# Feed-forward chunk sizes, the first layer norm's staging tile and step schedule, and the evacuation of a chunk's last up group

A Trainium2 kernel in Tile, reviewed for correctness before it was run.

## The reference

~~~python
import jax, jax.numpy as jnp
from jax import lax
import numpy as np
D_MODEL = 2048
BATCH = 1
SEQ = 256
DEPTH = 1
DEC_BATCH = 8
DEC_SEQ = 4
PAST_LEN = 2048
PAGE_SIZE = 128
D_CONV = D_MODEL // 2
CONV_A_WIDTH = 3
N_HEADS = 8
HEAD_DIM = 128
D_GDN = N_HEADS * HEAD_DIM
GDN_CONV_WIDTH = 4
CHUNK = 64
D_FF = 4 * D_MODEL
ALPHA = (2 * DEPTH) ** 0.25
BETA_INIT = (8 * DEPTH) ** -0.25
LN_EPS = 1e-5
NORM_EPS = 1e-6
SPLITS = (D_CONV, D_CONV, D_CONV, D_GDN, D_GDN, D_GDN, D_GDN, N_HEADS, N_HEADS, D_MODEL, D_MODEL)
D_PROJ = sum(SPLITS)
kernel_name = 'hybrid_shortconv_gdn_deepnorm_step'
def layer_norm(x, g, b):
    xf = x.astype(jnp.float32)
    mu = jnp.mean(xf, -1, keepdims=True)
    var = jnp.mean(jnp.square(xf - mu), -1, keepdims=True)
    return ((xf - mu) * lax.rsqrt(var + LN_EPS) * g.astype(jnp.float32) + b.astype(jnp.float32)).astype(x.dtype)
def l2norm(x):
    xf = x.astype(jnp.float32)
    return xf * lax.rsqrt(jnp.sum(xf * xf, -1, keepdims=True) + NORM_EPS)
def causal_depthwise_conv(u, buf, w):
    K = w.shape[0]
    L = u.shape[1]
    full = jnp.concatenate([buf.astype(u.dtype), u], axis=1)
    out = sum(full[:, j:j + L] * w[j] for j in range(K))
    return out, full[:, -(K - 1):]
def gated_delta_rule(q, k, v, g, beta, S0):
    Bsz, L, H, DK = q.shape
    DV = v.shape[-1]
    C = min(CHUNK, L)
    Lp = -(-L // C) * C
    pad = Lp - L
    if pad:
        padf = lambda a: jnp.pad(a, [(0, 0), (0, pad)] + [(0, 0)] * (a.ndim - 2))
        q, k, v, g, beta = padf(q), padf(k), padf(v), padf(g), padf(beta)
    N = Lp // C
    def chunks(a):
        return a.reshape(Bsz, N, C, H, -1).transpose(1, 0, 3, 2, 4)
    qc = chunks(q * (DK ** -0.5))
    kc = chunks(k)
    vc = chunks(v)
    gc = chunks(g[..., None])[..., 0]
    bc = chunks(beta[..., None])
    gcum = jnp.cumsum(gc, axis=-1)
    idx = jnp.arange(C)
    causal = idx[:, None] >= idx[None, :]
    strict = idx[:, None] > idx[None, :]
    diff = gcum[..., :, None] - gcum[..., None, :]
    decay = jnp.where(causal, jnp.exp(jnp.where(causal, diff, 0.0)), 0.0)
    kb = kc * bc
    M = jnp.where(strict, jnp.einsum('nbhid,nbhjd->nbhij', kb, kc) * decay, 0.0)
    eye = jnp.eye(C, dtype=jnp.float32)
    T = lax.linalg.triangular_solve(eye + M, jnp.broadcast_to(eye, M.shape),
                                    left_side=True, lower=True, unit_diagonal=True)
    u = T @ (vc * bc)
    w = T @ (kb * jnp.exp(gcum)[..., None])
    attn = jnp.einsum('nbhid,nbhjd->nbhij', qc, kc) * decay
    glast = gcum[..., -1:]
    kdec = kc * jnp.exp(glast - gcum)[..., None]
    qdec = qc * jnp.exp(gcum)[..., None]
    def step(S, xs):
        qd, kd, u_c, w_c, a_c, gl = xs
        v_new = u_c - w_c @ S
        o = qd @ S + a_c @ v_new
        S = S * jnp.exp(gl)[..., None] + jnp.einsum('bhcd,bhce->bhde', kd, v_new)
        return S, o
    S, o = lax.scan(step, S0, (qdec, kdec, u, w, attn, glast))
    o = o.transpose(1, 0, 3, 2, 4).reshape(Bsz, Lp, H, DV)[:, :L]
    return o, S
def hybrid_layer(x, conv_a_buf, gdn_buf, S0, w_in, conv_a_w, gdn_conv_w, a_log, dt_bias, gdn_norm_w,
                 w_a_out, w_b_out, w_o, ln1_g, ln1_b, w_up, w_down, ln2_g, ln2_b):
    Bsz, L, _ = x.shape
    proj = x @ w_in
    split_points = np.cumsum(SPLITS)[:-1].tolist()
    gB, gC, h, q, k, v, z, b_logit, a_logit, m_a, m_b = jnp.split(proj, split_points, axis=-1)
    conv_out, new_conv_a = causal_depthwise_conv(gC * h, conv_a_buf, conv_a_w)
    y_a = (gB * conv_out) @ w_a_out
    qkv, new_gdn_buf = causal_depthwise_conv(jnp.concatenate([q, k, v], -1), gdn_buf, gdn_conv_w)
    q, k, v = jnp.split(jax.nn.silu(qkv), 3, axis=-1)
    hs = (Bsz, L, N_HEADS, HEAD_DIM)
    qh = l2norm(q.reshape(hs))
    kh = l2norm(k.reshape(hs))
    vh = v.reshape(hs).astype(jnp.float32)
    beta = jax.nn.sigmoid(b_logit.astype(jnp.float32))
    g = -jnp.exp(a_log.astype(jnp.float32)) * jax.nn.softplus(a_logit.astype(jnp.float32) + dt_bias.astype(jnp.float32))
    o, S = gated_delta_rule(qh, kh, vh, g, beta, S0.astype(jnp.float32))
    o = o * lax.rsqrt(jnp.mean(o * o, -1, keepdims=True) + NORM_EPS) * gdn_norm_w.astype(jnp.float32)
    o = o * jax.nn.silu(z.reshape(hs).astype(jnp.float32))
    y_b = o.reshape(Bsz, L, D_GDN).astype(x.dtype) @ w_b_out
    merged = jax.nn.sigmoid(m_a) * y_a + jax.nn.sigmoid(m_b) * y_b
    x = layer_norm(ALPHA * x + merged @ w_o, ln1_g, ln1_b)
    hid = jnp.square(jax.nn.relu(x @ w_up))
    x = layer_norm(ALPHA * x + hid @ w_down, ln2_g, ln2_b)
    return x, new_conv_a, new_gdn_buf, S.astype(S0.dtype)
def run_trunk(x, st_conv_a, st_gdn_conv, st_gdn, w_in, conv_a_w, gdn_conv_w, a_log, dt_bias, gdn_norm_w,
              w_a_out, w_b_out, w_o, ln1_g, ln1_b, w_up, w_down, ln2_g, ln2_b):
    ca, cg, sg = [], [], []
    for l in range(DEPTH):
        x, c1, c2, s = hybrid_layer(x, st_conv_a[l], st_gdn_conv[l], st_gdn[l], w_in[l], conv_a_w[l], gdn_conv_w[l],
                                    a_log[l], dt_bias[l], gdn_norm_w[l], w_a_out[l], w_b_out[l], w_o[l],
                                    ln1_g[l], ln1_b[l], w_up[l], w_down[l], ln2_g[l], ln2_b[l])
        ca.append(c1)
        cg.append(c2)
        sg.append(s)
    return x, jnp.stack(ca), jnp.stack(cg), jnp.stack(sg)
def setup_inputs(seed: int = 0) -> dict:
    key = jax.random.key(seed)
    ks = jax.random.split(key, 24)
    f32 = jnp.float32
    nrm = lambda k, shape, s: jax.random.normal(k, shape, f32) * s
    col_scale = jnp.concatenate([
        jnp.ones((2 * D_CONV,), f32), jnp.full((D_CONV,), BETA_INIT, f32),
        jnp.ones((2 * D_GDN,), f32), jnp.full((D_GDN,), BETA_INIT, f32),
        jnp.ones((D_GDN + 2 * N_HEADS + 2 * D_MODEL,), f32)])
    dt = jnp.exp(jax.random.uniform(ks[5], (DEPTH, N_HEADS), f32, np.log(1e-3), np.log(1e-1)))
    return {
        'x_prompt': nrm(ks[0], (BATCH, SEQ, D_MODEL), 1.0),
        'x_sample': nrm(ks[1], (DEC_BATCH, DEC_SEQ, D_MODEL), 1.0),
        'state_conv_a': nrm(ks[2], (DEPTH, DEC_BATCH, CONV_A_WIDTH - 1, D_CONV), 1.0),
        'state_gdn_conv': nrm(ks[3], (DEPTH, DEC_BATCH, GDN_CONV_WIDTH - 1, 3 * D_GDN), 1.0),
        'state_gdn': nrm(ks[4], (DEPTH, DEC_BATCH, N_HEADS, HEAD_DIM, HEAD_DIM), 0.1),
        'w_in': nrm(ks[6], (DEPTH, D_MODEL, D_PROJ), D_MODEL ** -0.5) * col_scale,
        'conv_a_w': nrm(ks[7], (DEPTH, CONV_A_WIDTH, D_CONV), CONV_A_WIDTH ** -0.5),
        'gdn_conv_w': nrm(ks[8], (DEPTH, GDN_CONV_WIDTH, 3 * D_GDN), GDN_CONV_WIDTH ** -0.5),
        'a_log': jnp.log(jax.random.uniform(ks[9], (DEPTH, N_HEADS), f32, 1.0, 16.0)),
        'dt_bias': dt + jnp.log(-jnp.expm1(-dt)),
        'gdn_norm_w': 1.0 + nrm(ks[10], (DEPTH, HEAD_DIM), 0.02),
        'w_a_out': nrm(ks[11], (DEPTH, D_CONV, D_MODEL), BETA_INIT * D_CONV ** -0.5),
        'w_b_out': nrm(ks[12], (DEPTH, D_GDN, D_MODEL), BETA_INIT * D_GDN ** -0.5),
        'w_o': nrm(ks[13], (DEPTH, D_MODEL, D_MODEL), BETA_INIT * D_MODEL ** -0.5),
        'ln1_g': 1.0 + nrm(ks[14], (DEPTH, D_MODEL), 0.02),
        'ln1_b': nrm(ks[15], (DEPTH, D_MODEL), 0.02),
        'w_up': nrm(ks[16], (DEPTH, D_MODEL, D_FF), BETA_INIT * D_MODEL ** -0.5),
        'w_down': nrm(ks[17], (DEPTH, D_FF, D_MODEL), BETA_INIT * D_FF ** -0.5),
        'ln2_g': 1.0 + nrm(ks[18], (DEPTH, D_MODEL), 0.02),
        'ln2_b': nrm(ks[19], (DEPTH, D_MODEL), 0.02),
    }
def reference(x_prompt, x_sample, state_conv_a, state_gdn_conv, state_gdn, w_in, conv_a_w, gdn_conv_w, a_log,
              dt_bias, gdn_norm_w, w_a_out, w_b_out, w_o, ln1_g, ln1_b, w_up, w_down, ln2_g, ln2_b):
    bp = x_prompt.shape[0]
    dtp = x_prompt.dtype
    z_conv_a = jnp.zeros((DEPTH, bp, CONV_A_WIDTH - 1, D_CONV), dtp)
    z_gdn_conv = jnp.zeros((DEPTH, bp, GDN_CONV_WIDTH - 1, 3 * D_GDN), dtp)
    z_gdn = jnp.zeros((DEPTH, bp, N_HEADS, HEAD_DIM, HEAD_DIM), dtp)
    y_prompt, new_conv_a_prompt, new_gdn_conv_prompt, new_gdn_prompt = run_trunk(
        x_prompt, z_conv_a, z_gdn_conv, z_gdn, w_in, conv_a_w, gdn_conv_w, a_log, dt_bias, gdn_norm_w,
        w_a_out, w_b_out, w_o, ln1_g, ln1_b, w_up, w_down, ln2_g, ln2_b)
    y_sample, new_conv_a_sample, new_gdn_conv_sample, new_gdn_sample = run_trunk(
        x_sample, state_conv_a, state_gdn_conv, state_gdn, w_in, conv_a_w, gdn_conv_w, a_log, dt_bias, gdn_norm_w,
        w_a_out, w_b_out, w_o, ln1_g, ln1_b, w_up, w_down, ln2_g, ln2_b)
    return (y_prompt, y_sample, new_conv_a_prompt, new_gdn_conv_prompt, new_gdn_prompt,
            new_conv_a_sample, new_gdn_conv_sample, new_gdn_sample)
_drawn_inputs = setup_inputs
def setup_inputs(seed=0):
    import zlib
    import numpy as np
    out = dict(_drawn_inputs(seed))
    spreads = {}
    factors = {'gdn_norm_w': 32.5, 'ln1_g': 7.372, 'ln1_b': 7.294, 'ln2_g': 8.091, 'ln2_b': 8.28}
    for name, (base, spread) in spreads.items():
        noise = np.random.default_rng([zlib.crc32(name.encode()), seed]).standard_normal(out[name].shape)
        drawn = base * np.exp(spread * noise) if base else spread * noise
        out[name] = __import__('jax').numpy.asarray(drawn.astype(out[name].dtype))
    for name, factor in factors.items():
        out[name] = (out[name] * factor).astype(out[name].dtype)
    return out
~~~

## The kernel before

This version passed the check below.

Parts that the change does not touch are left out, as marked.

~~~python
from contextlib import ExitStack
import numpy as np
import concourse.bass as bass
import concourse.tile as tile
from concourse import mybir
from concourse._compat import with_exitstack
F32 = mybir.dt.float32
F32R = mybir.dt.float32r
I32 = mybir.dt.int32
AF = mybir.ActivationFunctionType
ALU = mybir.AluOpType
PSUM = bass.MemoryType.PSUM
P = 128
D = 2048
NP_ = 256
NS = 32
NT = NP_ + NS
NX = NT + 2
XP = NT + 32
NW = NT + 12
KT = D // P
H = 8
DFF = 8192
ALPHA = 2.0 ** 0.25
LN_EPS = 1e-5
NORM_EPS = 1e-6
INV_D = 1.0 / D
C_GB, C_GC, C_H, C_Q, C_K, C_V, C_Z, C_BA, C_MA, C_MB = (
    0, 1024, 2048, 3072, 4096, 5120, 6144, 7168, 7184, 9232)
GW = 256
KB = 4
AHEAD = 3
CHUNKS = (6, 6, 6, 6, 8)
LAST = len(CHUNKS) - 1
def _constants():
    k = np.arange(P)[:, None]
    m = np.arange(P)[None, :]
    f = {}
    f["ident"] = k == m
    f["lcum"] = (k <= m) & (k // 64 == m // 64)
    f["lrem"] = (k > m) & (k // 64 == m // 64)
    f["ones"] = np.ones((P, P))
    f["hm"] = k // 64 == m // 64
    i = np.arange(64)[None, :]
    f["lc"] = (k % 64) <= i
    f["mbias"] = np.where((k % 64) <= i, 0.0, -1e30)
    f["mask8"] = (k % 64) // 8 == i // 8
    f["m8"] = (k % 32) // 8 == i[:, 0:32] // 8
    f["i8"] = k % 8 == np.arange(8)[None, :]
    f["i8u"] = k % 8 < np.arange(8)[None, :]
    f["bo8"] = k // 8 == m // 8
    ks = k - 96
    mt = m % 32
    inb = (ks >= 0) & (ks // 4 == mt // 4)
    f["lcums"] = inb & (ks <= mt)
    f["lrems"] = inb & (ks > mt)
    f["lsp"] = ks == mt
    same = k // 4 == m // 4
    f["l4"] = same & (k <= m)
    f["mbias4"] = np.where(same & (k <= m), 0.0, -1e30)
    f["mask1s"] = same & (k % 2 == 0) & (m == k + 1)
    f["sel"] = (k // 32) == (np.arange(8)[None, :] % 4)
    f["bm3"] = (ks >= 0) & (ks // 4 == np.arange(8)[None, :])
# ... lines 64 to 72 left out
    late = ("sel96", "rowhi", "rowlo")
    for n, a in [(n, a) for n, a in f.items() if n not in early + late] + [(n, f[n]) for n in early + late]:
        if n in (early[0], late[0]):
            offs["early" if n == early[0] else "late"] = o
        a = np.broadcast_to(np.asarray(a, np.float32), (P, a.shape[1]))
        offs[n] = (o, o + a.shape[1])
# ... lines 79 to 93 left out
CF, CF_AT, CI, CI_AT = _constants()
@with_exitstack
def hybrid_kernel(ctx: ExitStack, tc: tile.TileContext, A):
    nc = tc.nc
    ctx.enter_context(tc.manual_schedule())
    def pool(name, bufs=1, **kw):
        return ctx.enter_context(tc.tile_pool(name=name, bufs=bufs, **kw))
# ... lines 101 to 104 left out
    mid_cm = tc.tile_pool(name="mid", bufs=1)
# ... lines 106 to 112 left out
    def gtile():
        n = nm("g")
        return gp.tile([P, 512], F32, tag="g", name=n)
    def bc(ap, n):
        sh = list(ap.shape)
        return ap.unsqueeze(len(sh)).to_broadcast(sh + [n])
    def bmid(ap, n):
        sh = list(ap.shape)
        return ap.unsqueeze(1).to_broadcast([sh[0], n] + sh[1:])
    act, dve, pe, gps, sp = nc.scalar, nc.vector, nc.tensor, nc.gpsimd, nc.sync
    def tt(out, a, b, op):
        dve.tensor_tensor(out=out, in0=a, in1=b, op=op)
    def stt(out, a, s, b, o0, o1):
        dve.scalar_tensor_tensor(out=out, in0=a, scalar=s, in1=b, op0=o0, op1=o1)
    MUL, ADD, SUB, MIN, MAX = ALU.mult, ALU.add, ALU.subtract, ALU.min, ALU.max
# ... lines 128 to 136 left out
    fill = []
    def at(i, f):
        due.setdefault(i, []).append(f)
    def load(i, steps=(), between=()):
# ... lines 141 to 143 left out
        t = wp.tile([P, KB, GW], F32, tag="raw", name=nm("raw"))
# ... lines 145 to 154 left out
    def split_hi(i, step=KB):
        if i < len(blocks):
            his[i] = wp.tile([P, KB, GW], F32R, tag="hi", name=nm("hi"))
            for k in range(0, KB, step):
                act.copy(his[i][:, k:k + step], raw[i][:, k:k + step])
    def split_lo(i, step=KB):
        if i < len(blocks):
            los[i] = wp.tile([P, KB, GW], F32R, tag="lo", name=nm("lo"))
            r = raw[i] if blocks[i][0].get("by_token") else raw.pop(i)
            for k in range(0, KB, step):
                tt(los[i][:, k:k + step], r[:, k:k + step], his[i][:, k:k + step], SUB)
    def by_line(ap):
        n = ap.shape[-1]
        if n % 48 == 12:
            return ap.rearrange("p (b a c) -> p a b c", a=3, c=4)
        if n % 48:
            return ap.rearrange("p (b a c) -> p a b c", a=4, c=4)
        return bass.AP(ap.tensor, ap.offset + 44, [tuple(ap.ap[0]), (-4, 12), (48, n // 48), (1, 4)])
    def stream(out, w, x, **kw):
        if x.shape[-1] % 4 == 0:
            out, x = by_line(out), by_line(x)
        pe.matmul(out, w, x, **kw)
    def matmuls(i):
# ... lines 178 to 181 left out
        if first:
            for m in members:
                m["ps"] = acp.tile([P, 2, 512], F32, tag="acc", name=nm("acc"))
# ... lines 185 to 207 left out
    NE, NL = CF_AT["early"], CF_AT["late"]
    cf = cp.tile([P, NE], F32, name="cf")
    ci = cp.tile([P, CI.shape[1]], I32, name="ci")
    ao0 = ap_.tile([P, 2, H, NT], F32, tag="ao", name="ao0").rearrange("p a h t -> p (a h t)")
# ... lines 212 to 223 left out
    xp.tile([P, 24], F32, tag="turn", name="turn")
    def wide(pl, tag, name, dt=F32R):
        return pl.tile([P, KT, XP], dt, tag=tag, name=name)[:, :, 0:NT]
    xh = wide(xp, "XH", "xh")
    xl = wide(xp, "XL", "xl")
    hw = mid.tile([P, 24, 28], F32, name="hw")
    hwa = mid.tile([P, 8, 19], F32, name="hwa")
    lnp = cp.tile([P, 33 + 56], F32, name="lnp")[:, 0:33]
    wbar = ao0[:, NL - NE:NL - NE + 16 * KT].rearrange("p (k c) -> p k c", c=16)
    arow = cp.tile([P, 2, 8], F32, name="arow")
    epsc = cp.tile([P, 3], F32, name="epsc")
    hmr, bo8 = (cp.tile([P, P], F32R, name=n) for n in ("hmr", "bo8"))
    stBA = mid.tile([P, 32, 32], F32, name="stBA")
# ... lines 237 to 240 left out
    def conv_evac(sec, G, p):
        def piece(t):
# ... lines 243 to 245 left out
            def f(ps):
# ... lines 247 to 257 left out
                act.copy(stB[:, ti, :].rearrange("p (g j) -> p g j", j=3),
                         pad[:, 256:319].rearrange("p (g s) -> p g s", s=7)[:, :, 0:3])
            def f2(ps):
                cv = tl["cv"]
                cs = cv[:, 259:315].rearrange("p (b s) -> p b s", s=7)[:, :, 0:4]
# ... lines 263 to 292 left out
    def h_evac(p):
        def f(ps):
            hs = gd["pool"].tile([P, 2, NT], F32, tag="hs", name=nm("hs"))
# ... lines 296 to 298 left out
    def gc_evac(p):
        def f(ps):
# ... lines 301 to 306 left out
            for t in range(2):
                sm = pc[:, t, 258:306].rearrange("p (b s) -> p b s", s=6)
                act.copy(sm[:, :, 0:2], hwa[:, 2 * p + t, 0:16].rearrange("p (b j) -> p b j", j=2))
                tt(sm[:, :, 2:6], ps[:, t, NP_:NT].rearrange("p (b s) -> p b s", s=4),
                   hs[:, t, NP_:NT].rearrange("p (b s) -> p b s", s=4), MUL)
        def f2(ps):
            pc, cc = gd["pc"], gd["cc"]
            for t in range(2):
                ti = 2 * p + t
                c = cc[:, t, 0:304]
                act.mul(c, pc[:, t, 0:304], hwa[:, ti, 16:17])
                for j in range(1, 3):
                    stt(c, pc[:, t, j:j + 304], hwa[:, ti, 16 + j:17 + j], c, MUL, ADD)
                act.copy(stA[:, ti, :].rearrange("p (g j) -> p g j", j=2),
                         pc[:, t, 256:310].rearrange("p (g s) -> p g s", s=6)[:, :, 0:2])
        return [f, f2]
    def gb_evac(p):
        def f(ps):
# ... lines 325 to 330 left out
        return [f]
    mark["conv"] = len(blocks)
    for p in range(4):
        add_group(w_in, C_H + GW * p, 0, KT, acts_x, h_evac(p))
        add_group(w_in, C_GC + GW * p, 0, KT, acts_x, gc_evac(p))
        add_group(w_in, C_GB + GW * p, 0, KT, acts_x, gb_evac(p))
    def z_evac(p):
        def f(ps):
            sz = gd["pool"].tile([P, 2, NT], F32, tag="hs", name=nm("sz"))
            act.activation(sz, ps[:, :, 0:NT], AF.Silu)
            o = gd["ao"][:, 1, 2 * p:2 * p + 2, :]
            stt(o, sz, lnp[:, 32:33], o, MUL, MUL)
        idle = lambda ps: None
        return [idle, idle, f] if p == 2 else [f]
    mark["z"] = len(blocks)
    for p in range(4):
        add_group(w_in, C_Z + GW * p, 0, KT, acts_x, z_evac(p))
    mark["merge"] = len(blocks)
    def sig_evac(ps):
        sg = ph["pool"].tile([P, 2, NT], F32, tag="sg", name=nm("sg"), bufs=2)
        act.activation(sg, ps[:, :, 0:NT], AF.Sigmoid)
        ph["sg"] = sg
    def ya_evac(p):
        def f(ps):
            tt(ph["mg"][:, 2 * p:2 * p + 2, :], ps[:, :, 0:NT], ph["sg"], MUL)
        return [f]
    def yb_evac(p):
        def f(ps):
            if p == 0:
                ph["mh"] = wide(ph["pool"], "R1", "mh")
                ph["ml"] = wide(ph["pool"], "R2", "ml")
            s = slice(2 * p, 2 * p + 2)
            t = ph["pool"].tile([P, 2, NT], F32, tag="yt", name=nm("yt"), bufs=2)
            tt(t, ps[:, :, 0:NT], ph["sg"], MUL)
            tt(t, t, ph["mg"][:, s, :], ADD)
            act.copy(ph["mh"][:, s, :], t)
            tt(ph["ml"][:, s, :], t, ph["mh"][:, s, :], SUB)
        return [f]
    for p in range(8):
# ... lines 370 to 374 left out
    def wo_evac(p):
        q = slice(2 * p, 2 * p + 2)
        def resid(ps):
            pl = ph["pool"]
            if p == 0:
                ph["dl"] = pl.tile([P, KT, XP], F32R, tag="R3", name="dl")
                ph["dh"] = pl.tile([P, KT, XP], F32R, tag="R4", name="dh")
                t = ap_.tile([P, 2, H, NT], F32, tag="ao", name="lns").rearrange("p a h t -> p (a h) t")
                ph["qa"], ph["da"], ph["c"] = t[:, 0:2], t[:, 2:4], t[:, 4]
                ph["ln"] = [t[:, 5 + u] for u in range(4)]
                dh, dl = ph["dh"], ph["dl"]
                gbc = lnp[:, 0:32].rearrange("p (a k) -> p k a", a=2)
                act.copy(hmr, ones)
                for u in (dh, dl):
                    gps.memset(u[:, :, NX:NW].bitcast(F32), 0.0)
                act.copy(dh[:, :, NT:NX], gbc)
                tt(dl[:, :, NT:NX], gbc, dh[:, :, NT:NX], SUB)
            ph["s"] = pl.tile([P, 2, NT], F32, tag="yt", name=nm("s"), bufs=2)
            dd = ph["s"]
            stt(dd, xh[:, q, :], ALPHA, ps[:, :, 0:NT], MUL, ADD)
            stt(dd, xl[:, q, :], ALPHA, dd, MUL, ADD)
            if p:
                tt(dd, dd, bmid(ph["c"], 2), SUB)
        def centre(ps):
            tt(ph["c"], ph["s"][:, 0, :], ph["s"][:, 1, :], ADD)
            ph["chl"] = high_low(ph["c"], "sg")
        def shift(ps):
            cps = gtile()
            dd = ph["s"]
            row_sums(cps[:, 0:NT], ph["chl"])
            act.mul(ph["c"], cps[:, 0:NT], 1.0 / 256)
            tt(dd, dd, bmid(ph["c"], 2), SUB)
        def scaled(ps):
            dd, qa, da = ph["s"], ph["qa"], ph["da"]
            sd = ph["pool"].tile([P, 2, NT], F32, tag="sg", name=nm("sd"), bufs=2)
            for u in range(2):
                k = 2 * p + u
                dve.tensor_scalar(out=sd[:, u, :], in0=dd[:, u, :], scalar1=lnp[:, k:k + 1], scalar2=None, op0=MUL)
            act.copy(ph["dh"][:, q, 0:NT], sd)
            tt(ph["dl"][:, q, 0:NT], sd, ph["dh"][:, q, 0:NT], SUB)
        def sums(ps):
            dd, qa, da = ph["s"], ph["qa"], ph["da"]
# ... lines 417 to 419 left out
            else:
                s2 = ph["pool"].tile([P, 2, NT], F32, tag="sg", name=nm("sq"), bufs=2)
# ... lines 422 to 429 left out
        if p == 0:
            return [resid, centre, lambda ps: None, shift, both(scaled, sums)]
        if p < 7:
            return [resid, both(scaled, sums)]
        return [both(resid, scaled, sums), halve, lambda ps: None, lambda ps: None, norms]
    def high_low(src, tag):
        t = ph["pool"].tile([P, 2, NT], F32R, tag=tag, name=nm("hl"), bufs=2)
        act.copy(t[:, 0], src)
        tt(t[:, 1], src, t[:, 0], SUB)
        return t
    def row_sums(out, hl):
        for u in range(2):
            pe.matmul(out, hmr, hl[:, u], start=(u == 0), stop=(u == 1))
    def halve(ps):
        for u, tag in (("da", "yt"), ("qa", "sg")):
            t = ph[u]
            tt(t[:, 0, :], t[:, 0, :], t[:, 1, :], ADD)
            ph[u + "hl"] = high_low(t[:, 0, :], tag)
    def norms(ps):
        s1, s2 = gtile(), gtile()
        for t, u in ((s1, "dahl"), (s2, "qahl")):
            row_sums(t[:, 0:NT], ph[u])
        dm, va, av, nb = ph["ln"]
        act.mul(dm, s1[:, 0:NT], INV_D)
        tt(va, dm, dm, MUL)
        stt(va, s2[:, 0:NT], INV_D, va, MUL, SUB)
        act.activation(va, va, AF.Sqrt, bias=epsc[:, 0:1])
        dve.reciprocal(out=av, in_=va)
        stt(nb, dm, -1.0, av, MUL, MUL)
        ph["acc"] = wide(ph["pool"], "R1", "acc", F32)
    def normal(p):
        tl = {}
        q = slice(2 * p, 2 * p + 2)
        def f():
            _, _, av, nb = ph["ln"]
            t = ph["pool"].tile([P, 2, NT], F32, tag="yt", name=nm("x1"), bufs=2)
            tt(t, ph["dh"][:, q, 0:NT], ph["dl"][:, q, 0:NT], ADD)
            tt(t, t, bmid(av, 2), MUL)
            for u in range(2):
                k = 2 * p + u
                stt(t[:, u, :], nb, lnp[:, k:k + 1], t[:, u, :], MUL, ADD)
            tl["t"] = t
        def f2():
            t = tl["t"]
            for u in range(2):
                k = 2 * p + u
                act.activation(t[:, u, :], t[:, u, :], AF.Identity, bias=lnp[:, 16 + k:17 + k])
            act.mul(ph["acc"][:, q, :], t, ALPHA)
        def f3():
            t, h = tl["t"], ph["dh"][:, q, 0:NT]
            act.copy(h, t)
            tt(ph["dl"][:, q, 0:NT], t, h, SUB)
        return f, f2, f3
    for p in range(8):
        add_group(A["w_o"][0], GW * p, 0, KT, lambda: (ph["mh"], ph["ml"]), wo_evac(p))
    def up_evac(c, p):
        tl = {}
        def f(ps):
            pl = ph["pool"]
            _, _, av, nb = ph["ln"]
            if p == 0:
                ph["hh"] = wide(xp, "XH", nm("hh"))
                ph["hl"] = wide(xp, "XL", nm("hl"))
            s = slice(2 * p, 2 * p + 2)
            r = pl.tile([P, 2, NT], F32, tag="sg", name=nm("r"), bufs=2)
            q = pl.tile([P, 2, NT], F32, tag="yt", name=nm("r2"), bufs=2)
            tl["q"] = q
            if c:
                act.activation(r, ps[:, :, 0:NT], AF.Relu)
                tt(q, r, r, MUL)
                return
            w = pl.tile([P, 2, 2], F32, tag="w2", name=nm("w2"), bufs=2)
            act.copy(w, ps[:, :, NT:NX])
            tt(q, ps[:, :, 0:NT], bmid(av, 2), MUL)
            for u in range(2):
                stt(q[:, u, :], nb, w[:, u, 0:1], q[:, u, :], MUL, ADD)
                act.activation(r[:, u, :], q[:, u, :], AF.Relu, bias=w[:, u, 1:2])
            tt(q, r, r, MUL)
        def f2(ps):
            s = slice(2 * p, 2 * p + 2)
            act.copy(ph["hh"][:, s, :], tl["q"])
            tt(ph["hl"][:, s, :], tl["q"], ph["hh"][:, s, :], SUB)
        def last(ps):
            f(ps)
            f2(ps)
        return [last] if p == CHUNKS[c] - 1 < 7 else [f, f2]
    def down_evac(c, p):
        def f(ps):
            a = ph["acc"][:, 2 * p:2 * p + 2, :]
            tt(a, a, ps[:, :, 0:NT], ADD)
        if c == LAST:
            idle = lambda ps: None
            if p == 0:
                return [f, idle, lambda ps: out_tiles(p)]
            if p in (2, 5):
                u = p // 3
                return [f, lambda ps: out_tiles(p), lambda ps: block_stats(u, range(4)),
                        lambda ps: (block_stats(u, range(4, 8)), block_rows(u), block_moves(u, (0, 1)))] + (
                            [idle] * (3 * u)) + [lambda ps: block_moves(u, (2, 3))]
            if p == 6:
                return [f, late_tiles, lambda ps: sample_means(0), lambda ps: sample_means(1)]
            gain = lambda ps: tt(ph["Y"][:, 0, 0:512], ph["Y"][:, 0, 0:512], ph["g2"][:, 0:512], MUL)
            return [f, lambda ps: tail_rows(p // 2), lambda ps: out_tiles(p)] + [gain] * (p == 4)
        return [f]
    def tail_consts():
        g3 = ph["pool"].tile([P, KT, NT], F32, tag="R2", name="g3").rearrange("p k t -> p (k t)")
        ph["g2"], ph["b2"], ph["late"] = g3[:, 0:D], g3[:, D:2 * D], g3[:, 2 * D:2 * D + CF.shape[1] - NL]
        gps.dma_start(ph["g2"], A["ln2_g"].to_broadcast([P, D]))
        gps.dma_start(ph["b2"], A["ln2_b"].to_broadcast([P, D]))
        gps.dma_start(ph["late"], A["cf"][:, NL:])
    def tail_tiles():
        pl = ph["pool"]
        g4 = pl.tile([P, D + 512], F32R, tag="R4", name="g4")
        ph["m5"], ph["st5"] = g4[0:6, 0:D], [g4[0:6, D + P * b:D + P * b + P] for b in range(2)]
        r5 = pl.tile([P, KT * XP], F32, tag="R3", name="r5")
# ... lines 545 to 556 left out
        for t, n in (("gs", "ln2_g"), ("bs", "ln2_b")):
            ph[t] = pl.tile([P, 2, NT], F32, tag="sg", name=t, bufs=2).rearrange("p a t -> p (a t)")[:, 0:512]
# ... lines 559 to 563 left out
    def tail_rows(n):
# ... lines 565 to 567 left out
        act.copy(m5, raw_)
        tt(lo, raw_, m5, SUB)
        dve.tensor_scalar(out=m5, in0=m5, scalar1=cst("rowhi")[0:6, 0:1], scalar2=None, op0=MUL)
        stt(m5, lo, cst("rowlo")[0:6, 0:1], m5, MUL, ADD)
    def turned(k):
        if k == 0:
            ph["Y"] = ap_.tile([P, 2, D], F32, tag="ao", name="Y")
            ph["tb"] = ph["Y"][:, 1, 0:6 * NP_].rearrange("p (k c) -> p k c", k=6)
        a = ph["acc"]
        dve.transpose(out=ph["tb"][:, k % 6], in_=a[:, k, 0:NP_])
        act.mul(a[:, k, P:NP_], a[:, k, P:NP_], ph["g2f"][:, k:k + 1])
    def out_tiles(p):
        for u in range(2):
# ... lines 581 to 584 left out
    def block_rows(u):
        bt = ph["bt"][:, u].rearrange("p (b q) s -> p q b s", b=2)
        for w in range(4):
            for q in range(4):
                (act.copy if q % 2 else gps.tensor_copy)(ph["bn"][32 * q:32 * q + 32, :, 4 * u + w, :],
                                                         bt[32 * w:32 * w + 32, q])
    def block_moves(u, qs):
        yv = ph["Y"][:, 0, 768 * u:768 * u + 768].rearrange("p (k w f) -> p w k f", k=6, w=4)
        for q in qs:
            for w in range(4):
                (act.copy if w % 2 else gps.tensor_copy)(yv[32 * q:32 * q + 32, w],
                                                         ph["tb"][32 * w:32 * w + 32, :, 32 * q:32 * q + 32])
    def sample_copy(w):
        act.copy(ph["cs"][:, w * P:w * P + P].rearrange("p (j t) -> p j t", j=4), ph["acc"][:, w::4, NP_:NT])
    def sample_turn(w0, first):
        for w in (w0, w0 + 1):
            pe.matmul(ph["sg2"][:, w * P:w * P + P], ph["cs"][:, w * P:w * P + P], ident,
                      start=not first or w == w0, stop=not first, is_transpose=True)
    def sample_stats(u):
        dve.bn_stats(out=ph["bns"][:, u, :], in_=ph["sg2"][:, 256 * u:256 * u + 256])
    def sample_sum():
        hs = ph["pool"].tile([P, 2, NT], F32, tag="yt", name="hs32", bufs=2)
        ph["hs32"] = hs.rearrange("p a t -> p (a t)")[:, 0:512].rearrange("p (k t) -> p k t", k=KT)
        tt(ph["hs32"], ph["hh"][:, :, NP_:NT], ph["hl"][:, :, NP_:NT], ADD)
        sample_copy(2)
        sample_copy(3)
    def sample_products():
        s4 = gtile()
        for k in range(KT):
            w = k % 4
            pe.matmul(s4[32 * w:32 * w + 32, 0:256], ph["hs32"][:, k, :], raw[mark["end"] + k // 4][:, w, :],
                      start=k < 4, stop=k >= KT - 4)
        ph["s4"] = ph["pool"].tile([P, 2, NT], F32, tag="yt", name="s4", bufs=2)[:, 0, 0:256]
        act.copy(ph["s4"], s4[:, 0:256])
    def late_tiles(ps):
        sample_turn(0, False)
        for u in range(2):
            sample_stats(u)
        a, sm, T0 = ph["acc"], ph["sm"], ph["T0"]
        for k in range(2):
            pe.matmul(T0[:, k * P:k * P + P], a[:, 12 + k, 0:P], ident, start=False, stop=False, is_transpose=True)
        for j in range(4):
            (act.copy if j % 2 else gps.tensor_copy)(ph["bnq"][:, j], ph["bns"][32 * j:32 * j + 32].rearrange("p k s -> p (k s)"))
        g = gtile()
        for k in range(2):
# ... lines 630 to 632 left out
    def sample_means(step):
        sm = ph["sm"]
        mq, mr = sm[0:32, 20:22], sm[:, 22:24]
        if step == 0:
            dve.bn_aggr(out=mq, in_=ph["bnq"])
            act.activation(mq[:, 1:2], mq[:, 1:2], AF.Sqrt, bias=epsc[0:32, 0:1])
            dve.reciprocal(out=mq[:, 1:2], in_=mq[:, 1:2])
            for j in range(4):
                (act.copy if j % 2 else gps.tensor_copy)(mr[32 * j:32 * j + 32], mq)
            return
        fin, bn = ph["fin"], ph["bn"]
        for b, n in ((0, 8), (1, 9)):
            dve.bn_aggr(out=fin[:, b, 1:3], in_=bn[:, b, 0:n])
            dve.tensor_scalar(out=fin[:, b, 2:3], in0=fin[:, b, 2:3], scalar1=fin[:, b, 0:1], scalar2=None, op0=MUL)
        stt(ph["Ys"], ph["sg2"], mr[:, 0:1], ph["gs"], SUB, MUL)
    kept = []
    def products(out, b, j, ks=range(KB)):
        h, l = kept[j]
        c = slice(b * P, b * P + P)
        for k in ks:
            kk = KB * j + k
            en = kk == KT - 1
            for x, w, stop in ((ph["hh"], h, False), (ph["hh"], l, False), (ph["hl"], h, en)):
                stream(out, x[:, kk, c], w[:, k, :], start=False, stop=stop)
    def first_tokens(i, k0):
        kept.append((his.pop(i), los.pop(i)))
        a = ph["acc"]
        if k0 == 0:
            ph["T0"] = acp.tile([P, 2, 512], F32, tag="acc", name=nm("acc"))[:, 0]
# ... lines 662 to 670 left out
    def final():
        a, fin, sm, Y, Ys = ph["acc"], ph["fin"], ph["sm"], ph["Y"], ph["Ys"]
        g2, b2 = ph["g2"], ph["b2"]
        T0 = ph["T0"]
        T1 = acp.tile([P, 2, 512], F32, tag="acc", name=nm("acc"))[:, 0, 0:256]
# ... lines 676 to 682 left out
        def centred(b, c, src):
            stt(Y[:, b, c], src, sm[:, 2 * b:2 * b + 1], g2[:, c], SUB, MUL)
        def finish_unit(b, n, offset=None):
            c = slice(512 * n, 512 * n + 512)
            stt(Y[:, b, c], Y[:, b, c], sm[:, 6 + b:7 + b], b2[:, c] if offset is None else offset, MUL, ADD)
# ... lines 688 to 693 left out
        R = ph["pool"].tile([P, 2, 6], F32R, tag="mv", name="R")
# ... lines 695 to 771 left out
    tx_cm = tc.tile_pool(name="tx", bufs=1)
    tx = tx_cm.__enter__()
    warm = tx.tile([P, P], mybir.dt.bfloat16, name="warm")
# ... lines 775 to 780 left out
    xr = [tx.tile([P, 2, 512], F32, name=f"xr{i}") for i in range(4)]
    xs4 = tx.tile([P, 512], F32, name="xs4")
    xpr = A["x_prompt"][0].rearrange("(b p) f -> p b f", p=P)
    xsr = A["x_sample"].rearrange("b t (c j p) -> c (b t) j p", j=4, p=P)
    xtb, xm = (tx.tile([P, 1024], F32, name=n) for n in ("xtb", "xm"))
    hwr = tx.tile([112, 768], F32, name="hwr")
    har = tx.tile([76, 256], F32, name="har")
    lnr = tx.tile([33, P], F32, name="lnr")
    raw[0] = wp.tile([P, KB, GW], F32, tag="raw", name=nm("raw"))
# ... lines 790 to 886 left out
    G_ = {}
    def gates(first):
        xs0 = gd["pool"].tile([P, 12 * NT + KT * 32], F32, tag="S0", name="xf0")
        xf = (xs0[:, 0:12 * NT].rearrange("p (k t) -> p k t", k=12), gd["pool"].tile([P, 4, NT], F32, tag="b4", name="xf1"))
# ... lines 891 to 906 left out
        ba = gd["pool"].tile([P, 2, NT], F32, tag="hs", name="ba")[:, 0, :]
# ... lines 908 to 912 left out
        bs = cp.tile([P, 3, 16], F32, name="bs")
# ... lines 914 to 916 left out
        be = cp.tile([P, 3, 2, 8], F32, name="be")
        beta, g = be[:, :, 0, :], be[:, :, 1, :]
        act.activation(beta, bs[:, :, 0:8], AF.Sigmoid)
        u = cp.tile([P, 3, 8], F32, name="gu")
        e = cp.tile([P, 3, 8], F32, name="ge")
        w = cp.tile([P, 3, 8], F32, name="gw")
        ea = cp.tile([P, 8], F32, name="gea")
# ... lines 924 to 933 left out
        gtmp = gd["pool"].tile([P, 512], F32, tag="U", name="gtmp")
# ... lines 935 to 938 left out
        sb = cp.tile([P, 2, 8], F32, name="gsb")
# ... lines 940 to 953 left out
        ge = cp.tile([P, 96], F32, name="gexp")
# ... lines 955 to 960 left out
        gpt = cp.tile([P, 6, 4, 4], F32, name="gpt")
        gsw = cp.tile([P, 4, 4], F32, name="gsw")
# ... lines 963 to 972 left out
        s4 = cp.tile([P, 4, 8], F32, name="s4")
        s1 = cp.tile([P, 4, 2], F32, name="s1")
# ... lines 975 to 978 left out
        sx = cp.tile([P, 4, 2], F32, name="sx")
# ... lines 980 to 990 left out
    def gdn(G):
# ... lines 992 to 995 left out
        S0 = pl.tile([P, 4, 8, P], F32, tag="S0", name=nm("S0"))
        def states_in(hh):
            gps.dma_start(S0[:, hh], A["state_gdn"][0, :, 4 * G + hh].rearrange("b d e -> d b e"))
        def T(shape, tag):
            return pl.tile(shape, F32, tag=tag, name=nm(tag))
# ... lines 1001 to 1055 left out
        glx = pl.tile([P, 2, 512], F32R, tag="vml", name=nm("glx"))
# ... lines 1057 to 1077 left out
        E = T([P, 4, 2, 64], "E")
# ... lines 1079 to 1127 left out
        mx = pl.tile([P, 2, 512], F32R, tag="vml", name=nm("mx"))
# ... lines 1129 to 1241 left out
        kr3 = pl.tile([P, 4, P], F32R, tag="gl", name=nm("kr3"))
# ... lines 1243 to 1256 left out
        def sample():
# ... lines 1258 to 1286 left out
            v3 = pl.tile([P, 4, P], F32R, tag="U", name=nm("v3"))
# ... lines 1288 to 1294 left out
            def spread(hh):
                if hh < 4:
                    vm[hh] = pl.tile([P, 8, P], F32R, tag=("vmh", "vml")[hh % 2], name=nm("vm"))
# ... lines 1298 to 1301 left out
            for hh in range(4):
# ... lines 1303 to 1305 left out
                for j in range(2):
# ... lines 1307 to 1309 left out
                    for u in range(4):
                        b = 4 * j + u
                        stt(S0[:, hh, b], S0[:, hh, b], G_["egls"][:, b, 4 * G + hh:4 * G + hh + 1],
                            pn[:, u * P:u * P + P], MUL, ADD)
            yield
            store(3)
        def store(hh):
            gps.dma_start(A["new_gdn_sample"][0, :, 4 * G + hh].rearrange("b d e -> d b e"), S0[:, hh])
        while cur[0] < mark["kqv_end", G] + 3:
            yield
        aux.append(sample())
        S = T([P, 4, P], "E")
        o = T([P, 4, 2, P], "xt")
        for c in range(4):
            blk, half = c // 2, c % 2
            if c:
# ... lines 1326 to 1329 left out
                for hh in range(4):
                    r = rows[hh % 2]
                    stt(v[r, c, hh // 2, :], p1[r, hh, :], G_["neg"][r, c, 2 * G + hh // 2:2 * G + hh // 2 + 1],
                        v[r, c, hh // 2, :], MUL, ADD)
                for par in range(2):
# ... lines 1335 to 1352 left out
            if c == 0:
                for par in range(2):
                    act.copy(S[:, par::2, :], p3[par])
                act.copy(o[:, c], p4v)
            else:
                for hh in range(4):
                    stt(S[:, hh, :], S[:, hh, :], G_["egl"][:, blk, 4 * G + hh, half:half + 1],
                        p3[hh % 2][:, hh // 2, :], MUL, ADD)
                tt(o[:, c], o[:, c], p4v, ADD)
# ... lines 1362 to 1364 left out
        gps.dma_start(A["new_gdn_prompt"][0, 0, hs].rearrange("h d e -> d h e"), S)
        while not done:
            yield
        so = T([P, 9], "so")
# ... lines 1369 to 1373 left out
        sq9 = T([P, 9], "sq9")
        act.mul(sq9, ss[:, 9:18], 1.28e-4)
        stt(so, so, 1.0 / P, sq9, MUL, ADD)
        act.activation(so, so, AF.Sqrt, bias=epsc[:, 2:3])
        dve.reciprocal(out=so, in_=so)
        tt(of, of, bc(so[:, 0:8], P), MUL)
        act.mul(osm, osm, so[:, 8:9])
        ot = v.rearrange("p c r x -> p (c r x)")
        dve.transpose(out=ot, in_=o.rearrange("p c r x -> p (c r x)"))
        otv = ot.rearrange("p (c r j x) -> p j r c x", c=4, r=2, j=4)
        yield
        for w in range(4):
            for j in range(4):
                h = 4 * G + 1 - w // 2
                ao = gd["ao"][32 * j:32 * j + 32, 1, h:4 * G + 4:2, 0:NP_].rearrange("p r (c t x) -> p t r c x", c=4, t=2)
                (gps.tensor_copy if j % 2 else act.copy)(ao[:, w % 2], otv[32 * w:32 * w + 32, j])
            if w == 1:
                yield
# ... lines 1392 to 1396 left out
    def states_out(t0, t1, npr, n, tag, prompt, sample):
        st = gd["pool"].tile([P, t1 - t0, 32], F32, tag=tag, name=nm("st"))
# ... lines 1399 to 1404 left out
    def side():
        first = gdn(0)
        yield from gates(first)
        for G in range(2):
            while cur[0] < mark["kqv", G] + 20 or aux:
                yield
            yield from first if G == 0 else gdn(G)
            if G == 0:
                states_out(0, 24, 3, 27, "kdec", A["new_gdn_conv_prompt"][0, 0], A["new_gdn_conv_sample"][0])
# ... lines 1414 to 1417 left out
    his[0] = wp.tile([P, KB, GW], F32R, tag="hi", name=nm("hi"))
    los[0] = wp.tile([P, KB, GW], F32R, tag="lo", name=nm("lo"))
    t, h0, l0 = raw.pop(0), his[0], los[0]
    def split_first(k):
        for u in (2 * k, 2 * k + 1):
            act.copy(h0[:, u], t[:, u])
            tt(l0[:, u], t[:, u], h0[:, u], SUB)
    def turns(ts):
        for g in ts:
            g()
    def second_tile():
        turns(t0[2:4])
        o0[1]()
        split_first(1)
    def second_half():
        t1, o1 = steps[1]()
        turns(t1)
        for f in o1:
            f()
    idle = lambda: None
    turns(t0[0:2])
    xs_out = x_sample(0)
    warm_up(1, 2)
    act.copy(h0[:, 0], t[:, 0])
    o0[0](dve.tensor_copy)
    xs_out()
    tt(l0[:, 0], t[:, 0], h0[:, 0], SUB)
    act.copy(h0[:, 1], t[:, 1])
    tt(l0[:, 1], t[:, 1], h0[:, 1], SUB)
    fill.extend([second_tile, idle, idle, idle, second_half])
    rest = [lambda: sp.dma_start(cf[:, 128:], A["cf"][:, 128:NE]),
            lambda: sp.dma_start(cfe, A["cf"][:, NE:NL]),
            lambda: sp.dma_start(wbar, w_in[:, C_BA:C_BA + 16].rearrange("(k p) c -> p k c", p=P)),
            lambda: (sp.dma_start(ci, A["ci"]),
                     sp.dma_start(arow[:, 0, :], A["a_log"].to_broadcast([P, 8])),
                     sp.dma_start(arow[:, 1, :], A["dt_bias"].to_broadcast([P, 8])))]
    load(4)
    later_loads()
    sgen = side()
    gcm = None
    for p in range(8):
        for n, f in enumerate(normal(p)):
            at(mark["down", 0] + 2 + 3 * p + n, f)
    short = [mark["down", c] for c, n in enumerate(CHUNKS) if n < 8]
    for i in range(len(blocks)):
        cur[0] = i
        ahead = AHEAD if i > 9 else 2
        if i == 10:
            split_hi(i + 2)
            split_lo(i + 2)
        if i > 5:
            split_hi(i + ahead)
        if i in (1, 3):
            a_, s_, b_ = x_fill(i // 2 + 1)
            fill.extend([idle, a_, s_, b_])
        if i == 5:
            fill.extend([idle, idle, lambda: x_sample(3)()])
        if i == 6:
            fill.extend([idle, idle, idle, idle, hist_tiles, hist_tiles2])
        if i == 7:
            tx_cm.__exit__(None, None, None)
            gcm = tc.tile_pool(name="gdn", bufs=1)
            gpool = gcm.__enter__()
            gd["pool"] = gpool
            gd["w1"] = [gpool.tile([P, 640], F32, tag=f"w1{u}", name=f"w1{u}") for u in range(2)]
            for w in gd["w1"]:
                gps.memset(w[:, 0:3], 0.0)
            gps.memset(stBA, 0.0)
            for G in range(2):
                gd["kq", G] = gpool.tile([P, 4, 4, 2, 64], F32, tag="kq", name=f"kq{G}", bufs=2)
                gd["kqs", G] = gpool.tile([P, 2, 4, 8, 4], F32, tag="kqs", name=f"kqs{G}", bufs=2)
                gd["v", G] = gpool.tile([P, 2, 4, 2, 64], F32, tag="vf", name=f"vf{G}")
                gd["vs", G] = gpool.tile([P, 4, 8, 4], F32, tag="vfs", name=f"vfs{G}")
        if i > 7 and sgen:
            if i == mark["merge"]:
                for _ in sgen:
                    pass
                sgen = None
            else:
                next(sgen, None)
                if aux and next(aux[0], aux) is aux:
                    aux.pop(0)
            if i == mark["z"] + 4:
                states_out(24, 32, 2, 18, "vf", A["new_conv_a_prompt"][0, 0], A["new_conv_a_sample"][0])
            if i == mark["conv"] + 1:
                gd["ao"] = ap_.tile([P, 2, H, NT], F32, tag="ao", name="ao")
        late = i >= mark["end"] - 1 or i in short
        if i > 5 and not late:
            split_lo(i + ahead)
        for f in due.pop(i, ()):
            f()
        if late:
            split_lo(i + ahead)
        if i == mark["merge"]:
            gcm.__exit__(None, None, None)
            mid_cm.__exit__(None, None, None)
            p3 = pool("p3")
            ph["pool"] = p3
            r1 = wide(p3, "R1", "ahl")
            r4 = wide(p3, "R4", "ohl")
            ph["mg"] = wide(p3, "R3", "mg", F32)
            def halves(key, r, src):
                for q in range(2):
                    s = slice(4 * q, 4 * q + 4)
                    s8 = slice(8 + 4 * q, 12 + 4 * q)
                    act.copy(r[:, s, 0:NT], src[:, s, :])
                    tt(r[:, s8, 0:NT], src[:, s, :], r[:, s, 0:NT], SUB)
                ph[key + "h"], ph[key + "l"] = r[:, 0:8, :], r[:, 8:16, :]
            halves("a", r1, gd["ao"][:, 0])
            at(i + 9, lambda: halves("o", r4, gd["ao"][:, 1]))
        if i == mark["down3"]:
            tail_tiles()
        if i == mark["down3"] - 60:
            tail_consts()
        if i == mark["end"] - 3:
            sample_sum()
        if i == mark["end"] - 1:
            sample_products()
        matmuls(i)
# ... lines 1537 to 1556 left out
_INS = ['x_prompt', 'x_sample', 'state_conv_a', 'state_gdn_conv', 'state_gdn', 'w_in', 'conv_a_w', 'gdn_conv_w',
        'a_log', 'dt_bias', 'gdn_norm_w', 'w_a_out', 'w_b_out', 'w_o', 'ln1_g', 'ln1_b', 'w_up', 'w_down',
        'ln2_g', 'ln2_b']
_OUTS = [('y_prompt', (1, 256, 2048)), ('y_sample', (8, 4, 2048)), ('new_conv_a_prompt', (1, 1, 2, 1024)),
# ... lines 1561 to 1563 left out
def kernel(**inputs):
# ... lines 1565 to 1570 left out
    for name, a in given.items():
        arrays[f"in_{name}_dram"] = a
        aps[name] = nc.dram_tensor(f"in_{name}_dram", a.shape, mybir.dt.from_np(a.dtype), kind="ExternalInput").ap()
    for i, (name, shape) in enumerate(_OUTS):
        aps[name] = nc.dram_tensor(f"out_{i}_dram", shape, F32, kind="ExternalOutput").ap()
# ... lines 1576 to 1580 left out
~~~

## The change

The feed-forward is re-cut into chunks of 4, 6, 6, 8 and 8 groups, so that the first down product starts sooner. The normalised activations of the first layer norm move from short-lived `yt` tiles into one wide tile `xn` in the `R2` buffer that `w_o` has finished with. The work of each feature pair becomes four small steps, three pairs of them running already under the first up chunk. The last up group of chunk 0 is evacuated half by half, so that `hh` and `hl` reach the tensor engine earlier.

~~~diff
--- before.py
+++ after.py
@@ -29,9 +29,9 @@
     0, 1024, 2048, 3072, 4096, 5120, 6144, 7168, 7184, 9232)
 GW = 256
 KB = 4
 AHEAD = 3
-CHUNKS = (6, 6, 6, 6, 8)
+CHUNKS = (4, 6, 6, 8, 8)
 LAST = len(CHUNKS) - 1
 def _constants():
     k = np.arange(P)[:, None]
     m = np.arange(P)[None, :]
@@ -457,30 +457,29 @@
         dve.reciprocal(out=av, in_=va)
         stt(nb, dm, -1.0, av, MUL, MUL)
         ph["acc"] = wide(ph["pool"], "R1", "acc", F32)
     def normal(p):
-        tl = {}
         q = slice(2 * p, 2 * p + 2)
-        def f():
-            _, _, av, nb = ph["ln"]
-            t = ph["pool"].tile([P, 2, NT], F32, tag="yt", name=nm("x1"), bufs=2)
+        def scaled():
+            if "xn" not in ph:
+                ph["xn"] = wide(ph["pool"], "R2", "xn", F32)
+            t = ph["xn"][:, q, :]
             tt(t, ph["dh"][:, q, 0:NT], ph["dl"][:, q, 0:NT], ADD)
-            tt(t, t, bmid(av, 2), MUL)
-            for u in range(2):
-                k = 2 * p + u
-                stt(t[:, u, :], nb, lnp[:, k:k + 1], t[:, u, :], MUL, ADD)
-            tl["t"] = t
-        def f2():
-            t = tl["t"]
-            for u in range(2):
-                k = 2 * p + u
-                act.activation(t[:, u, :], t[:, u, :], AF.Identity, bias=lnp[:, 16 + k:17 + k])
-            act.mul(ph["acc"][:, q, :], t, ALPHA)
-        def f3():
-            t, h = tl["t"], ph["dh"][:, q, 0:NT]
+            tt(t, t, bmid(ph["ln"][2], 2), MUL)
+        def moved():
+            for k in (2 * p, 2 * p + 1):
+                t = ph["xn"][:, k, :]
+                stt(t, ph["ln"][3], lnp[:, k:k + 1], t, MUL, ADD)
+        def offset():
+            for k in (2 * p, 2 * p + 1):
+                t = ph["xn"][:, k, :]
+                act.activation(t, t, AF.Identity, bias=lnp[:, 16 + k:17 + k])
+            act.mul(ph["acc"][:, q, :], ph["xn"][:, q, :], ALPHA)
+        def parts():
+            t, h = ph["xn"][:, q, :], ph["dh"][:, q, 0:NT]
             act.copy(h, t)
             tt(ph["dl"][:, q, 0:NT], t, h, SUB)
-        return f, f2, f3
+        return scaled, moved, offset, parts
     for p in range(8):
         add_group(A["w_o"][0], GW * p, 0, KT, lambda: (ph["mh"], ph["ml"]), wo_evac(p))
     def up_evac(c, p):
         tl = {}
@@ -509,10 +508,28 @@
             s = slice(2 * p, 2 * p + 2)
             act.copy(ph["hh"][:, s, :], tl["q"])
             tt(ph["hl"][:, s, :], tl["q"], ph["hh"][:, s, :], SUB)
         def last(ps):
-            f(ps)
-            f2(ps)
+            if c:
+                f(ps)
+                f2(ps)
+                return
+            pl = ph["pool"]
+            _, _, av, nb = ph["ln"]
+            r, q = (pl.tile([P, 2, NT], F32, tag=t, name=nm("r"), bufs=2) for t in ("sg", "yt"))
+            w = pl.tile([P, 2, 2], F32, tag="w2", name=nm("w2"), bufs=2)
+            act.copy(w, ps[:, :, NT:NX])
+            for u in range(2):
+                tt(q[:, u], ps[:, u, 0:NT], av, MUL)
+                stt(q[:, u], nb, w[:, u, 0:1], q[:, u], MUL, ADD)
+                act.activation(r[:, u], q[:, u], AF.Relu, bias=w[:, u, 1:2])
+            for u in range(2):
+                k = 2 * p + u
+                tt(q[:, u], r[:, u], r[:, u], MUL)
+                act.copy(ph["hh"][:, k, :], q[:, u])
+            for u in range(2):
+                k = 2 * p + u
+                tt(ph["hl"][:, k, :], q[:, u], ph["hh"][:, k, :], SUB)
         return [last] if p == CHUNKS[c] - 1 < 7 else [f, f2]
     def down_evac(c, p):
         def f(ps):
             a = ph["acc"][:, 2 * p:2 * p + 2, :]
@@ -1455,10 +1472,15 @@
     later_loads()
     sgen = side()
     gcm = None
     for p in range(8):
-        for n, f in enumerate(normal(p)):
-            at(mark["down", 0] + 2 + 3 * p + n, f)
+        done4 = normal(p)
+        if p < 3:
+            when = [mark["up"] + 6 + 4 * p, mark["up"] + 7 + 4 * p, mark["up"] + 8 + 4 * p, mark["down", 0] + 1 + p]
+        else:
+            when = [mark["down", 0] + 4 + 3 * (p - 3) + n for n in (0, 0, 1, 2)]
+        for i, f in zip(when, done4):
+            at(i, f)
     short = [mark["down", c] for c, n in enumerate(CHUNKS) if n < 8]
     for i in range(len(blocks)):
         cur[0] = i
         ahead = AHEAD if i > 9 else 2
~~~

## The check

The check is the build for the chip, then a run in the instruction-level simulator with its race detector on. The run must end, and the outputs must be finite and agree with the reference within bounds. The ways it can end:

A. it passes
B. a data race: two accesses to the same memory (SBUF, PSUM or DRAM) that nothing orders, a PSUM bank conflict among them
C. a semaphore race: a wait that different increments can meet, or an increment or clear that is not ordered with a wait and can change what the wait sees
D. deadlock or hang: instructions wait on each other for ever, whether the build finds the cycle, the simulator stops, or the run times out
E. NaN or inf turns up in an output or on the way
F. wrong values: finite, but they differ from the reference by more than the check allows
G. a read of memory that was never written or still holds another tile's data, or an access out of bounds
H. the build refuses the kernel: no space, an operand or instruction that the hardware rules do not allow, or a check of the builder such as low-precision accumulation
I. the chip stops the program with an error

## The review, before the run

**Chunk sums and shapes.** 4+6+6+8+8 = 32 groups of 256 columns, which is 8192. Chunk 0 now has 16 up blocks (4 groups of 4). Its down part has 8 k-tiles, so 2 blocks per group and 16 blocks in all, where it had 24.

**When evacuations run.** The scheduling lines are left out, but the shown code pins them.
- `z_evac(3)` takes a tile from `gd["pool"]`, and its group's last block is `mark["merge"] - 1`. The pool is closed in iteration `merge`, just after `due.pop(i, ())`. The first piece must therefore run no later than one step after the group's last block.
- The delayed `split_lo` at `i in short` also fits that one step.
- The old schedule fits exactly. The old `f2` wrote `acc` at down0+3+3p, and the evacuation of group p came at down0+3p+3. The normal step was registered before the loop, so it ran first.

**`acc`, the doubtful place.** `down_evac` does `tt(a, a, ps[:, :, 0:NT], ADD)`, so it reads `acc[:, 2p:2p+2]`. The only earlier writer of that region is `offset`, with `act.mul(ph["acc"][:, q, :], ph["xn"][:, q, :], ALPHA)`. Under the new cut, group p ends at block down0+2p+1 and is evacuated at down0+2p+2. Steps relative to down0:

| p | offset | evacuation |
|---|---|---|
| 0, 1, 2 | -8, -4, 0 | 2, 4, 6 |
| 3 | 5 | 8 |
| 4 | 8 | 10 |
| 5 | 11 | 12 |
| 6 | 14 | 14 (offset registered first) |
| 7 | 17 | 16 |

The offsets advance by 3 and the evacuations by 2. At p = 7 the add is issued one iteration before its seed.

Automatic dependencies cannot repair this, because issue order defines which write a read sees. `acc[:, 14:16]` has not been written in this tile. Its `R1` bytes were last written as `mh`, the `w_o` operand, so the simulator should refuse the read. If the read were let through, the later `act.mul` would overwrite the sum, and features 1792 to 2047 would lose chunk 0's down product. Reordering the down groups would not obviously help, since some group still ends at block 15.

**`xn` in `R2`: safe.** `ml` is last read by `w_o` at up-1, and the first `scaled` is at up+6. The last `parts` is at down0+18. `tail_consts` takes `R2` much later, 60 blocks before `down3`. The byte size equals that of `ml`.

**`av` and `nb`: safe.** `norms` falls at up+4, before `scaled` at up+6. It is registered before the first up evacuation of the same step.

**`dh` and `dl` overwritten by `parts`: safe.** The earliest `parts` is at down0+1, after up chunk 0 has read them. Up chunk 1 starts at down0+16 and reads k-tiles 12 to 15 at down0+19. `parts(7)` is at down0+18.

**`hh` and `hl` of the last up group: safe.** `last` runs at down0, and k-tiles 6 and 7 are first read at down0+1. The new branch computes the same formula, and both halves of `r`, `q` and `w` are written before they are read. Chunk 3 now takes `[f, f2]`; `f2` is at +1 and the use is at +3.

**Slots and PSUM: safe.** `normal` no longer takes `yt`, so pressure on that tag falls. No bank use or accumulation flag changes.

**Build.** `mark["up"]` is not visible in the shown lines. A missing key would stop the build.

**Numerics.** The arithmetic of each step is unchanged.

The place that deserves the least trust is `when` for p ≥ 3, at p = 7.

Chances: A 13%, B 2%, C 1%, D 2%, E 2%, F 9%, G 65%, H 5%, I 1%.

Forecast: G

## The result

The version read memory that it had not written, or went out of bounds.

~~~text
RuntimeError: Attempt to read data for sbuf tensor acc_9769 (id: 945) accessed memory that's potentially conflicting with
  - mh_7212 (line 226, id: 665)
~~~

## The repair

A later version passed the same check. Against the failing version:

~~~diff
--- before.py
+++ after.py
@@ -1471,19 +1471,19 @@
     load(4)
     later_loads()
     sgen = side()
     gcm = None
     for p in range(8):
         done4 = normal(p)
         if p < 3:
             when = [mark["up"] + 6 + 4 * p, mark["up"] + 7 + 4 * p, mark["up"] + 8 + 4 * p, mark["down", 0] + 1 + p]
         else:
-            when = [mark["down", 0] + 4 + 3 * (p - 3) + n for n in (0, 0, 1, 2)]
+            when = [mark["down", 0] + 3 * (p - 2) + n for n in (0, 0, 1, 2)]
         for i, f in zip(when, done4):
             at(i, f)
     short = [mark["down", c] for c, n in enumerate(CHUNKS) if n < 8]
     for i in range(len(blocks)):
         cur[0] = i
         ahead = AHEAD if i > 9 else 2
         if i == 10:
             split_hi(i + 2)
             split_lo(i + 2)
~~~

## Why

**The fault.** The change moves two clocks that must agree. `CHUNKS = (4, 6, 6, 8, 8)` cuts the first down product from 12 to 8 k-tiles, and so from 3 blocks per group to 2 at `KB = 4`. The seeding steps for p ≥ 3 still advance by 3 blocks per pair: `when = [mark["down", 0] + 4 + 3 * (p - 3) + n for n in (0, 0, 1, 2)]`.

The pair of features `2p, 2p+1` of `acc` is seeded by `offset`, with `act.mul(ph["acc"][:, q, :], ph["xn"][:, q, :], ALPHA)`. `down_evac` then adds to it with `tt(a, a, ps[:, :, 0:NT], ADD)`. The seed comes at down0 + 3p − 4. The add comes at down0 + 2p + 2, one step after the group's last block.

| p | seed | add |
|---|---|---|
| 3 | 5 | 8 |
| 4 | 8 | 10 |
| 5 | 11 | 12 |
| 6 | 14 | 14 |
| 7 | 17 | 16 |

At p = 6 both fall in one iteration. The seed runs first, because its `at` call stands before the block loop. At p = 7 the add is issued one iteration before the seed.

**The message.** `acc` is created with tag `"R1"`, the tag of `mh`, which `yb_evac` filled over all 16 feature tiles. When the add of p = 7 reads `acc[:, 14:16]`, nothing has written that region through `acc`. Its bytes still belong to `mh`, and the simulator refuses the read: `acc_9769` conflicts with `mh_7212`. Automatic ordering does not help. A read is ordered after writes issued before it, and the needed write is issued later.

**The repair.** Its single changed line, `mark["down", 0] + 3 * (p - 2) + n`, moves every step for p ≥ 3 one block earlier. Seeds fall at 4, 7, 10, 13 and 16, against adds at 8, 10, 12, 14 and 16. At p = 7 both share an iteration and the seed runs first, by order of registration. The add now reads α times the normalised activations, so the fault is cured and not merely hidden.

The two runs also fix the place. If the adds came one step earlier, the repaired p = 7 (seed 16, add 15) would fail too. If they came one step later, the failing p = 7 would have been in order (seed 17, add 17). So 2p + 2 is right, and p = 7 is the only pair that fails.

The shift for p = 3 to 6 is not needed for this fault, since those pairs were already in order. Moving p = 7 alone should suffice (not run). The three early pairs, the wide `xn` tile in `R2` and the half-by-half `last` stand unchanged in the version that passed. They have nothing to do with the failure.

**What is not settled.** The scheduling code in `matmuls` is left out, so the evacuation step is inferred from the marks and the two runs. The repaired p = 7 has no spare step.

## On a chip

It would do harm: nothing shown has the chip track which tile owns SBUF bytes, so the add would take stale `mh` data and the later `act.mul` would overwrite the sum. Features 1792 to 2047 would then lose chunk 0's down product, an eighth of the hidden width, with no error raised. This rests on the code; whether the difference would exceed the check's bounds was not run.

## The review in hindsight

The review named the cause, the pair and the letter. The deciding step was the table of offsets against evacuations, with the remark "The offsets advance by 3 and the evacuations by 2." That turned a schedule that looks plausible at p = 3 into a crossing at p = 7.

It could fill the table although the scheduling lines are left out. It bounded the evacuation delay from above by the closing of the pool that `z_evac` uses, and checked the result against the old schedule, which had the seed and the add in the same iteration.

It also foresaw how the message would come about, naming `R1` and `mh` as the former owner of the bytes. Its doubt about `mark["up"]` was closed by the run, which got past the build. No real flaw shows in the argument.

## What to carry to other kernels

When a change alters how many steps a producer or consumer takes per trip, write both schedules as formulas in the trip number and compare them at the last trip as well as the first. A stride of 3 against a stride of 2, with a head start of three steps at trip 3, is level at trip 6 and late at trip 7. Automatic dependency tracking follows the order in which the code issues accesses, so it cannot restore a seed that is issued after the accumulation that reads it. Where seed and use land in the same step, check which of them was registered first.
